# A change to a kernel

A Trainium2 kernel in raw Bass. Each change is traced through the code before it is run; then its result is given, and at the end why.

## The inputs

From the reference program:

~~~python
D_MODEL = 1024
BATCH = 1
SEQ = 256
DEPTH = 2
N_GROUPS = 4
GROUP_HEADS = 4
GROUP_WIDTH = D_MODEL // N_GROUPS
HEAD_DIM = GROUP_WIDTH // GROUP_HEADS
MIX_WIDTH = N_GROUPS * GROUP_WIDTH
CONV_WIDTH = 3
RWKV_DECAY_RANK = 64
RWKV_ICLR_RANK = 64
RWKV_GATE_RANK = 128
RWKV_GN_EPS = 64e-5
RET_CHUNK = 128
MLA_Q_RANK = 384
MLA_KV_RANK = 128
MLA_NOPE = 64
MLA_ROPE = 32
MLA_V = 64
ATTN_BLOCK = 128
D_FF = 2816
ROPE_BASE = 10000.0
NORM_EPS = 1e-6
MAX_POS_OFFSET = 4096
IN_SPLITS = (
    GROUP_WIDTH, GROUP_WIDTH, GROUP_WIDTH,
    GROUP_WIDTH, GROUP_WIDTH, GROUP_WIDTH,
    RWKV_DECAY_RANK, RWKV_DECAY_RANK,
    RWKV_ICLR_RANK, RWKV_ICLR_RANK,
    RWKV_GATE_RANK,
    GROUP_WIDTH, GROUP_WIDTH, GROUP_WIDTH, GROUP_WIDTH,
    MLA_Q_RANK, MLA_KV_RANK + MLA_ROPE,
)
IN_WIDTH = sum(IN_SPLITS)
N_MIXERS = 2
N_POOL_LAYERS = (DEPTH + 1) // 2
N_DN_LAYERS = DEPTH // 2
RMS_EPS = 1e-6
POOL_WINDOWS = (2, 4, 8, 16)
POOL_GROUPS = len(POOL_WINDOWS)
DN_CONV = 4
def setup_inputs(seed=0):
    out = dict(first_inputs(seed))
    for name, value in second_inputs(seed + 1).items():
        if name != "x":
            out[name + "_2"] = value
    return out
def setup_inputs(seed=0):
    import zlib
    import numpy as np
    out = dict(_drawn_inputs(seed))
    spreads = {}
    factors = {'rwkv_w2_f': 22.199,
     'rwkv_w2_b': 8.0,
     'rwkv_a2_b': 2.682,
     'rwkv_k_k': 87.629,
     'rwkv_lnx_b': 5.166,
     'ret_gn_g': 3.316,
     'mla_q_a_norm': 8.0,
     'mla_kv_a_norm': 4.969,
     'moe_router_b_2': 5.485,
     'rwkv_k_a': 2.718,
     'rwkv_lnx_g': 2.687}
    for name, (base, spread) in spreads.items():
        noise = np.random.default_rng([zlib.crc32(name.encode()), seed]).standard_normal(out[name].shape)
        drawn = base * np.exp(spread * noise) if base else spread * noise
        out[name] = __import__('jax').numpy.asarray(drawn.astype(out[name].dtype))
    for name, factor in factors.items():
        out[name] = (out[name] * factor).astype(out[name].dtype)
    return out
~~~

## The kernel

This version passes the check below. Parts that the changes do not touch are left out, as marked.

~~~python
from contextlib import ExitStack
import numpy as np
import concourse.bass as bass
from concourse import mybir
F32 = mybir.dt.float32
F32R = mybir.dt.float32r
BF16 = mybir.dt.bfloat16
I32 = mybir.dt.int32
U32 = mybir.dt.uint32
ALU = mybir.AluOpType
ACT = mybir.ActivationFunctionType
AX = mybir.AxisListType
P = 128
D = 1024
C = D // P
S = 256
TT = S // P
DEPTH = 2
# ... lines 19 to 21 left out
FG = FF // GW
EG = EF // GW
E = 8
IN_W = 3488
TILE = C * GW
RAW = 6
SPLIT = 3
FAR = 6
EPS = 1e-6
HALF = 512
LAYER_VECS = [("ffn1_norm", 8), ("mix_norm", 8), ("ffn2_norm", 8), ("conv_w", 6), ("rwkv_w0_f", 2),
              ("rwkv_w0_b", 2), ("rwkv_a0_f", 2), ("rwkv_a0_b", 2), ("rwkv_k_k", 2), ("rwkv_k_a", 2),
              ("rwkv_r_k", 2), ("rwkv_lnx_g", 2), ("rwkv_lnx_b", 2), ("ret_gn_g", 2),
              ("mla_q_a_norm", 3), ("mla_kv_a_norm", 1)]
LV = {}
# ... lines 37 to 40 left out
NLV = _at
SECOND_VECS = [("final_norm", 8), ("norm_mix_g_2", 16), ("norm_ffn_g_2", 16), ("dn_norm_g_2", 1), ("dn_conv_w_2", 96)]
SV = {}
_at = 0
for _name, _n in SECOND_VECS:
    SV[_name] = _at
    _at += _n
NSV = _at
CONST = {}
_cw = 0
for _name, _n in [("ident", 128), ("small", 16), ("ones", 128), ("bdones", 128), ("stack", 64), ("low64", 6 * 64), ("up64", 6 * 64), ("strict_low64", 64), ("strict_up64", 64),
# ... lines 52 to 56 left out
SMALL = {"eps": 0, "gn_eps": 1, "half_pi": 2, "nope": 3, "zero": 4, "one": 5}
def constants():
# ... lines 59 to 64 left out
    put("ident", np.eye(P))
# ... lines 66 to 102 left out
    sm[:, SMALL["one"]] = 1.0
    put("small", sm)
    return c
def vectors(inputs):
    rows = [np.asarray(inputs[name])[l].reshape(n, P) for l in range(DEPTH) for name, n in LAYER_VECS]
# ... lines 108 to 114 left out
def pool_bands():
    t = np.arange(S)
    bands = np.zeros((P, 4, BAND_W), np.float32)
    for g, width in enumerate((2, 4, 8, 16)):
# ... lines 119 to 123 left out
FLAGS = ["arrived", "consts", "x_in", "vecs", "x_part", "sq_part", "mean", "root", "y_part", "scaled", "transposed", "norm_hi", "row_made", "row_taken",
         "xt_ready", "pos_in", "angles", "decay_in", "grow_in", "x_out"]
# ... lines 126 to 130 left out
               "rk_eMK", "rk_X", "rk_Xsb", "rk_wu", "rk_wsb", "rk_usb", "rk_h", "rk_gp", "rk_gsb", "rk_s",
               "rk_ssb", "rk_prodd", "rk_bonus", "rk_y", "rk_dev", "rk_sqd", "rk_yn", "rk_yT"]
SOLVE_FLAGS = ["sol_T0", "sol_T1", "sol_TT0", "sol_TT1", "sol_y0", "sol_y1", "sol_ysb0", "sol_ysb1", "sol_z0", "sol_z1"]
SECOND_FLAGS = ["pooled", "pool_u0", "pool_u", "pool_m", "pool_hi", "pool_w", "pool_r", "x_final", "narrow_in", "narrow_hi", "narrow_lo", "narrow_sum", "narrow_row", "narrow_done", "dn_z0", "dn_z", "dn_sp", "dn_tap", "dn_gc", "dn_eg",
# ... lines 135 to 141 stand in the diff
APART = ("rwkv", "dn_in", "dn_core")
SECOND_PLAN = ['pool', 'ffn3', 'dn_in', 'dn_core', 'dn_out', 'route', 'moe', 'final2']
def build(nc, a, out):
    with ExitStack() as ctx:
# ... lines 146 to 151 left out
        vec = sb("vec", [P, DEPTH * NLV + NSV])
        raw = sb("raw", [P, RAW, TILE])
        whi = sb("whi", [P, SPLIT, TILE], F32R)
        wlo = sb("wlo", [P, SPLIT, TILE], F32R)
        xboth = sb("xboth", [P, C, 2, S], F32R)
        xhi, xlo = xboth[:, :, 0, :], xboth[:, :, 1, :]
        hhi = sb("hhi", [P, 2, 2, S], F32R)
        hlo = sb("hlo", [P, 2, 2, S], F32R)
        work = sb("work", [P, WORK])
        U = sb("U", [P, 32, S])
        rope = sb("rope", [P, 4, S])
# ... lines 163 to 165 left out
        tiny = sb("tiny", [P, 128])
        dn_tiny = sb("dn_tiny", [P, 288])
        dn_rows = sb("dn_rows", [P, 16])
        nar = sb("nar", [P, C * 16])
# ... lines 170 to 172 left out
        idx_u = sb("idx_u", [P, TT, E], U32)
        zero = sb("zero", [P, HALF], BF16)
        ps = ctx.enter_context(nc.psum_tensor("ps", [P, 8, HALF], F32))
        def const(name, lo=0, n=None, p=P):
            s, w = CONST[name]
            return con[0:p, s + lo:s + lo + (w if n is None else n)]
        def small(name, p=P):
            return const("small", SMALL[name], 1, p)
# ... lines 181 to 186 left out
        far_landed = [sem(f"far_landed{i}") for i in range(FAR)]
        far_free = [sem(f"far_free{i}") for i in range(FAR)]
# ... lines 189 to 211 left out
        def take(eng, s, n=1):
            eng.wait_ge(s, n)
            eng.sem_clear(s)
# ... lines 215 to 217 left out
        def section_end_pool(pool):
            pool.wait_ge(f["arrived"], 3)
            pool.sem_clear(flag_range)
            for k in go.values():
                pool.sem_inc(k, 1)
        def raw_slot(n):
            return raw[:, n % RAW, :], raw_landed[n % RAW], raw_free[n % RAW]
        def load_tile(sp, n, src, slot_of=raw_slot):
            buf, landed, free_ = slot_of(n)
            take(sp, free_)
            sp.dma_start(buf[:, 0:src.shape[1] * src.shape[2]]
                         .rearrange("p (c f) -> p c f", c=src.shape[1]), src).then_inc(landed, 16)
        def load_apart(sp, n, src):
            take(sp, raw_free[n % RAW])
            dst = raw[:, n % RAW, :].rearrange("p (c a f) -> p c a f", c=C, a=2)
            for i in range(2):
                sp.dma_start(dst[:, :, i, :], src[:, :, 3 * i * P:(3 * i + 1) * P]).then_inc(raw_landed[n % RAW], 16)
        def cols(w, row0, col0, width=GW, blocks=C):
            return w[bass.ds(row0, blocks * P), bass.ds(col0, width)].rearrange("(c p) f -> p c f", p=P)
        def split_hi(act, n, width=TILE, landed=16, slot_of=raw_slot):
            buf, here, _ = slot_of(n)
            act.wait_ge(here, landed)
            act.sem_clear(here)
            act.copy(whi[:, n % SPLIT, 0:width], buf[:, 0:width]).then_inc(hi_ready[n % RAW], 1)
        def split_lo(dve, n, width=TILE, slot_of=raw_slot):
            buf, _, free_ = slot_of(n)
            dve.tensor_tensor(wlo[:, n % SPLIT, 0:width], buf[:, 0:width], whi[:, n % SPLIT, 0:width],
                              ALU.subtract).then_inc(split_ready[n % SPLIT], 1)
# ... lines 246 to 261 left out
        PARTS = [(t, s) for t in range(TT) for s in range(2)]
        def x_half(t, s):
            return x[:, t, s * HALF:(s + 1) * HALF]
        def squares_scalar(act, scratch=work[:, WORK - HALF:WORK]):
            act.activation(tiny[:, 72:73], small("one"), ACT.Sqrt)
            for i, (t, s) in enumerate(PARTS):
                act.wait_ge(f["x_part"], i + 1)
                if i == len(PARTS) - 1:
                    act.sem_clear(f["x_part"])
                act.activation(scratch, x_half(t, s), ACT.Square, scale=1.0 / 32,
                               accum_out=tiny[:, i:i + 1])
                act.drain().then_inc(f["sq_part"], 1)
                if i >= 2:
                    act.wait_ge(f["mean"], i - 1)
                    if i == len(PARTS) - 1:
                        act.sem_clear(f["mean"])
                    act.activation(tiny[:, 2 + i + 6:2 + i + 7], tiny[:, 2 + i:2 + i + 1], ACT.Sqrt).then_inc(f["root"], 1)
        def norm_scalar(act, gain, first, scratch=work[:, WORK - HALF:WORK]):
            squares_scalar(act, scratch)
            for c in range(C):
                act.wait_ge(f["transposed"], c + 1)
                if c == C - 1:
                    act.sem_clear(f["transposed"])
                act.activation(xhi[:, c, :], turned_x(c, first), ACT.Copy, scale=gain(c)).then_inc(f["norm_hi"], 1)
        def mean_vector(dve, t):
            dve.wait_ge(f["sq_part"], 2 * t + 2)
            if t == TT - 1:
                dve.sem_clear(f["sq_part"])
            dve.tensor_scalar(tiny[:, 4 + t:5 + t], tiny[:, 2 * t:2 * t + 1], tiny[:, 2 * t + 1:2 * t + 2], EPS,
                              ALU.add, ALU.add).then_inc(f["mean"], 1)
        def rstd_vector(dve, t):
            if t == TT - 1:
                mean_vector(dve, t)
            dve.wait_ge(f["root"], t + 1)
            if t == TT - 1:
                dve.sem_clear(f["root"])
            dve.reciprocal(tiny[:, 6 + t:7 + t], tiny[:, 10 + t:11 + t])
            dve.drain()
        def scale_vector(dve):
            for t in range(TT):
                rstd_vector(dve, t)
                dve.tensor_scalar(turn[:, t, :], const("ident"), tiny[:, 6 + t:7 + t], None,
                                  ALU.mult).then_inc(f["scaled"], 1)
        def norm_vector(dve, gain, first):
            scale_vector(dve)
            for c in range(C):
                dve.wait_ge(f["norm_hi"], c + 1)
                if c == C - 1:
                    dve.sem_clear(f["norm_hi"])
                dve.scalar_tensor_tensor(out=xlo[:, c, :], in0=turned_x(c, first), scalar=gain(c), in1=xhi[:, c, :],
                                         op0=ALU.mult, op1=ALU.subtract).then_inc(f["xt_ready"], 1)
        BY_HALF = [(t, s) for s in range(2) for t in range(TT)]
        def squares_of(act, order, i, flag="x_part"):
            t, s = order[i]
            act.wait_ge(f[flag], i + 1)
            act.activation(work[:, WORK - HALF:WORK], x_half(t, s), ACT.Square, scale=1.0 / 32,
                           accum_out=tiny[:, 2 * t + s:2 * t + s + 1])
            act.drain().then_inc(f["sq_part"], 1)
        def means_vector(dve):
            take(dve, f["sq_part"], len(PARTS))
            dve.tensor_tensor(tiny[:, 4:4 + TT], tiny[:, 0:2 * TT:2], tiny[:, 1:2 * TT:2], ALU.add).then_inc(f["mean"], 1)
        def roots_of(act):
            take(act, f["mean"])
            act.activation(tiny[:, 10:10 + TT], tiny[:, 4:4 + TT], ACT.Sqrt, bias=small("eps")).then_inc(f["root"], 1)
        def enter_scalar(act, gain, order=PARTS, splits=None):
# ... lines 327 to 331 left out
            for s in range(2):
                act.wait_ge(f["transposed"], s + 1)
                if s == 1:
                    act.sem_clear(f["transposed"])
                for c in range(4 * s, 4 * s + 4):
                    act.activation(xhi[:, c, :], turned_x(c, FFN_BANK), ACT.Copy, scale=gain(c)).then_inc(f["norm_hi"], 1)
# ... lines 338 to 345 left out
        def enter_vector(dve, gain, splits=None):
            for c in range(C):
# ... lines 348 to 350 left out
                if c == C - 1:
                    dve.sem_clear(f["norm_hi"])
                dve.scalar_tensor_tensor(out=xlo[:, c, :], in0=turned_x(c, FFN_BANK), scalar=gain(c), in1=xhi[:, c, :],
                                         op0=ALU.mult, op1=ALU.subtract).then_inc(f["xt_ready"], 1)
# ... lines 355 to 360 left out
        def factor_vector(dve, scale):
            for t in range(TT):
                dve.tensor_scalar(turn[:, t, :], const("ident"), tiny[:, 6 + t:7 + t], None, ALU.mult)
            dve.tensor_scalar(tiny[:, 12:12 + TT], tiny[:, 6:6 + TT], scale, None, ALU.mult)
            dve.drain().then_inc(f["scaled"], 1)
        def enter_tensor(pe, order=PARTS):
            def turn_block(t, c):
                return pe.transpose(turned_x(c, FFN_BANK)[:, t * P:(t + 1) * P], x[:, t, c * P:(c + 1) * P], const("ident"))
            def turn_blocks(*blocks):
                for t, c in blocks:
                    tr = turn_block(t, c)
                return tr
            first, second = [(0, c) for c in range(4)], [(1, c) for c in range(4)]
            pe.wait_ge(f["x_part"], 1)
            turn_blocks(*first)
            pe.wait_ge(f["x_part"], 2)
            if order is PARTS:
                turn_blocks((0, 4), (0, 5))
                pe.wait_ge(f["x_part"], 3)
                turn_blocks(*second).then_inc(f["transposed"], 1)
                pe.wait_ge(f["x_part"], 4)
                rest = [(0, 6), (0, 7)]
            else:
                turn_blocks(*second).then_inc(f["transposed"], 1)
                pe.wait_ge(f["x_part"], 3)
                turn_blocks((0, 4), (0, 5), (0, 6))
                pe.wait_ge(f["x_part"], 4)
                rest = [(0, 7)]
            turn_blocks(*rest, *((1, c) for c in range(4, 8))).then_inc(f["transposed"], 1)
        def row_tensor(pe):
            take(pe, f["scaled"])
            pe.sem_clear(f["x_part"])
# ... lines 393 to 402 left out
        def norm_tensor(pe, first):
            for t in range(TT):
                pe.wait_ge(f["scaled"], t + 1)
                if t == TT - 1:
                    pe.sem_clear(f["scaled"])
                for c in range(C):
                    mm = pe.matmul(turned_x(c, first)[:, t * P:(t + 1) * P], x[:, t, c * P:(c + 1) * P], turn[:, t, :],
                                   start=True, stop=True)
                    if t == TT - 1:
                        mm.then_inc(f["transposed"], 1)
        def wait_xt(pe, c):
            pe.wait_ge(f["xt_ready"], c + 1)
            if c == C - 1:
                pe.sem_clear(f["xt_ready"])
        FFN_BANK = 4
# ... lines 418 to 420 left out
        def refill_scalar(act, n):
            take(act, tile_done[(n - 1) % SPLIT])
            split_hi(act, n - 1 + SPLIT)
# ... lines 424 to 504 left out
        def ffn_scalar(act, n, groups):
            def gate(m, q):
                take(act, tile_done[m % SPLIT])
                act.copy(two(sil[:, q, :]), two_parts(GATE_BANK)[1]).then_inc(gate_copied, 1)
                split_hi(act, m + SPLIT)
                take(act, gate_summed)
                act.activation(sil[:, q, :], sil[:, q, :], ACT.Silu)
# ... lines 512 to 561 left out
        def add_y(dve, scale, after_first=lambda: None, mean_ahead=False):
# ... lines 563 to 594 left out
                    dve.sem_inc(f["x_part"], 1)
# ... lines 596 to 619 left out
        def second_vec(name, first=0):
            at = DEPTH * NLV + SV[name] + first
            return lambda c: vec[:, at + c:at + c + 1]
# ... lines 623 to 684 left out
        def project_scalar(act, n, total, dst, width=lambda j: TILE, ahead=lambda j: None):
# ... lines 686 to 691 left out
        def project_vector(dve, n, total, dst, rows=lambda j: slice(0, P), width=lambda j: TILE, ahead=lambda j: None):
# ... lines 693 to 698 left out
        def add_out(part, name, row0=lambda l: l * D, early=lambda act: None, mean_ahead=False, begin=lambda dve: None):
            tiles = C // 2
            def stream(sp, n, l):
                for j in range(tiles):
                    load_tile(sp, n + j, cols(w[name], row0(l) + 2 * j * P, 0, D, 2))
                return n + tiles
            def tensor(pe, n, l):
                for j in range(tiles):
                    down(pe, n + j, tuple([h[:, 2 * j + b, :] for b in range(2)] for h in (xhi, xlo)), TT,
                         j == tiles - 1, fresh=(j == 0))
                return n + tiles
            def scalar(act, n, l):
                early(act)
                for j in range(tiles - 1):
                    refill_scalar(act, n + j + 1)
                return n + tiles
            def vector(dve, n, l):
                begin(dve)
                for j in range(tiles - 1):
                    refill_vector(dve, n + j + 1)
                add_y(dve, 1.0, mean_ahead=mean_ahead)
                return n + tiles
            STREAM[part], TENSOR[part], VECTOR[part], SCALAR[part] = stream, tensor, vector, scalar
# ... lines 722 to 735 left out
        QD = 96
# ... lines 737 to 749 left out
        def halves_of(bank, n=2, r=slice(0, P)):
            return ps[r, bank:bank + n, :].rearrange("p k (b t) -> p (k b) t", b=2)
        def half_of(bank, i, r=slice(0, P)):
# ... lines 753 to 845 left out
        def mla_turn_tensor(pe):
            for h in range(4):
# ... lines 848 to 850 left out
                for k in range(TT):
                    for t in range(TT):
                        tr = pe.transpose(ps[:, 3 + h, k * S + t * P:k * S + (t + 1) * P],
# ... lines 854 to 892 left out
        def mix_in_scalar(act, n, l):
# ... lines 894 to 898 left out
            for p, j in enumerate(IN_ORDER):
# ... lines 900 to 916 left out
                elif p == 9:
                    act.wait_ge(f["mla_max"], 1)
                    for h in range(4):
                        for t in range(TT):
                            i = 2 * h + t
                            e = act.activation(probs[:, h, t, :], half_of(3 + h, t), ACT.Exp, bias=tiny[:, 16 + i:17 + i],
                                               scale=QD ** -0.5, accum_out=tiny[:, 24 + i:25 + i])
# ... lines 924 to 944 left out
        def mla_norm_vector(dve):
# ... lines 946 to 948 left out
            for c in range(4):
                gain = layer_vec("mla_q_a_norm")(c) if c < 3 else layer_vec("mla_kv_a_norm")(0)
                st = dve.scalar_tensor_tensor(out=U[:, U_QA + c, :], in0=U[:, U_QA + c, :], scalar=gain,
# ... lines 952 to 1074 left out
        def four(bank):
            return ps[:, bank, :].rearrange("p (c m) -> p c m", c=4)
# ... lines 1077 to 1126 left out
        U_flat = U.rearrange("p b t -> p (b t)")
# ... lines 1128 to 1161 left out
        MASKS = (("low64", "up64", "strict_up64", "incl_up64"), ("up64", "low64", "strict_low64", "incl_low64"))
# ... lines 1163 to 1179 left out
        def rk_scalar(act, n, l):
# ... lines 1181 to 1220 left out
            act.activation(tiny[:, 56:64], tiny[:, 48:56], ACT.Sqrt, bias=small("gn_eps"),
                           scale=1.0 / 64).then_inc(f["rk_std"], 1)
# ... lines 1223 to 1421 left out
        def rk_evacuate_vector(dve, d):
            lo, up, strict, incl = MASKS[d]
# ... lines 1424 to 1435 left out
        def rk_state_vector(dve, d, k):
            c = RANK[d][k]
            dve.wait_ge(f["rk_s"], 2 * (k - 1) + d + 1)
            for b in range(2):
                st = dve.scalar_tensor_tensor(out=rk_S[d][:, k - 1, b, :], in0=ps[:, H_BANK[d], (2 * (k - 1) + b) * 64:(2 * (k - 1) + b + 1) * 64],
# ... lines 1441 to 1456 left out
        def rk_vector(dve, n, l):
# ... lines 1458 to 1477 left out
            for b in range(2):
                st = dve.scalar_tensor_tensor(out=by_pair(rk_prod)[:, b, :], in0=U[:, U_R + b, :],
# ... lines 1480 to 1614 left out
            pe.sem_clear(f["x_part"])
# ... lines 1616 to 1627 left out
        def pool_scalar(act, n, l):
            def hi(g):
# ... lines 1630 to 1640 left out
            for p in range(POOL_TILES):
                m = n + p
                take(act, tile_done[m % SPLIT])
                act.activation(pool_u[:, p % 2, 0, :], ps[:, pool_bank(p, 0), 0:GW], ACT.Copy,
                               scale=pool_r[:, 0:1]).then_inc(f["pool_u0"], 1)
# ... lines 1646 to 1653 left out
        def pool_vector(dve, n, l):
            def lo(g):
                hi, lo_ = pool_parts(g)
# ... lines 1657 to 1663 left out
                dve.tensor_tensor(x_half(t, s), ps[:, 2 * t + s, :], x_half(t, s), ALU.add).then_inc(f["x_part"], 1)
# ... lines 1665 to 1699 left out
        NH = 8
# ... lines 1701 to 1725 left out
        dn_sq, dn_on = dn_W, th_in(work[:, 0:2048])
        dn_out = work[:, 2048:4096].rearrange("p (h t) -> p h t", h=NH)
# ... lines 1728 to 1731 left out
        def per_token(col, t, lo=0, n=NH, m=P):
# ... lines 1733 to 1741 left out
        def dn_norm_small_scalar(act, src, cols_n):
            act.wait_ge(f["narrow_in"], 16)
            act.copy(nar_hi[:, 0:C * cols_n], nar[:, 0:C * cols_n]).then_inc(f["narrow_hi"], 1)
        def narrow_vector(dve, cols_n):
            dve.wait_ge(f["narrow_hi"], 1)
            dve.tensor_tensor(nar_lo[:, 0:C * cols_n], nar[:, 0:C * cols_n], nar_hi[:, 0:C * cols_n],
                              ALU.subtract).then_inc(f["narrow_lo"], 1)
        def narrow_tensor(pe, cols_n):
            pe.wait_ge(f["narrow_lo"], 1)
            for c in range(C):
                for k, (wn, part) in enumerate(((nar_hi, 0), (nar_lo, 0), (nar_hi, 1))):
                    mm = pe.matmul(ps[0:cols_n, 7, 0:S], wn[:, c * cols_n:(c + 1) * cols_n], (xhi, xlo)[part][:, c, :],
                                   start=(c == 0 and k == 0), stop=(c == C - 1 and k == 2))
            mm.then_inc(f["narrow_sum"], 1)
        def narrow_row_vector(dve, cols_n):
            dve.wait_ge(f["narrow_sum"], 1)
            dve.tensor_copy(nar_row[0:cols_n, :], ps[0:cols_n, 7, 0:S]).then_inc(f["narrow_row"], 1)
        def narrow_turn_tensor(pe, cols_n):
            pe.wait_ge(f["narrow_row"], 1)
            for t in range(TT):
                tr = pe.transpose(ps[:, 6, t * cols_n:(t + 1) * cols_n], nar_row[0:cols_n, t * P:(t + 1) * P],
                                  const("ident", p=cols_n, n=cols_n))
            tr.then_inc(f["narrow_done"], 1)
# ... lines 1765 to 1827 left out
        def dn_in_scalar(act, n, l):
# ... lines 1829 to 1841 left out
            for j in range(DN_TILES):
# ... lines 1843 to 1877 left out
                for b in range(2):
                    if j < DN_CONV:
                        tap = act.activation(dn_pre[j % 2][:, b, :], dn_bank(m, b), ACT.Copy,
                                             scale=second_vec("dn_conv_w_2")(72 + 2 * j + b))
# ... lines 1882 to 1888 left out
        def dn_in_vector(dve, n, l):
# ... lines 1890 to 1893 left out
            for j in range(DN_TILES):
                if j == 1:
                    narrow_row_vector(dve, 16)
                elif j == 4:
                    dve.wait_ge(f["vecs"], 32)
# ... lines 1899 to 1908 left out
                elif j == 10:
                    dve.wait_ge(f["dn_eg"], 1)
                    dve.tensor_tensor(dn_tail, ps[:, 6, 16:32].rearrange("p (t h) -> p t h", t=TT), dn_gc,
                                      ALU.subtract).then_inc(f["dn_tail"], 1)
# ... lines 1913 to 1947 left out
                if j < DN_CONV:
                    dve.wait_ge(f["dn_tap"], j + 1)
                    for k in (2, 1, 0):
                        for b in range(2):
                            st = 3 - k
                            dst = dn_pre[j % 2][:, b, st:S]
# ... lines 1954 to 1961 left out
        def dn_turn_tensor(pe, round_, src, t):
            if round_:
                pe.wait_ge(f["dn_taken"], round_)
            for h in range(NH):
                tr = pe.transpose(ps[:, 6 + h // 4, (h % 4) * P:(h % 4 + 1) * P], U[:, src + h, t * P:(t + 1) * P],
                                  const("ident"))
            tr.then_inc(f["dn_turned"], 1)
        def dn_core_tensor(pe):
# ... lines 1970 to 2011 left out
            def read_out(c, h, bank_):
                t, r = c // 2, HALVES[c % 2]
                dst = ps[:, bank_, h * 64:(h + 1) * 64]
# ... lines 2015 to 2025 left out
            for h in range(NH):
                one, two_ = read_out(1, h, 4)
# ... lines 2028 to 2062 left out
            for t in range(TT):
                pe.wait_ge(f["dn_on"], t + 1)
                for h in range(NH):
                    tr = pe.transpose(ps[:, (6, 0)[t] + h // 4, (h % 4) * P:(h % 4 + 1) * P], dn_on[:, t, h, :],
                                      const("ident"))
                tr.then_inc(f["dn_oT"], 1)
# ... lines 2069 to 2071 left out
        def dn_out_tensor(pe, t, bank):
# ... lines 2073 to 2086 left out
            mm.then_inc(f["dn_o"], 1)
        def dn_core_scalar(act):
            def take_turned(round_, t, *pairs):
                act.wait_ge(f["dn_turned"], round_)
                for h in range(NH):
                    for dst, col in pairs:
                        st = act.activation(dst[:, t, h, :], ps[:, 6 + h // 4, (h % 4) * P:(h % 4 + 1) * P], ACT.Copy,
                                            scale=col[:, t, h:h + 1])
                st.then_inc(f["dn_taken"], 1)
            take_turned(1, 0, (dn_v, dn_vs))
            for t in range(TT):
                act.wait_ge(f["dn_Lt"], t + 1)
                act.copy(dn_LT[t], bank(4 + t)).then_inc(f["dn_LTs"], 1)
# ... lines 2100 to 2104 left out
            for t in range(TT):
                act.wait_ge(f["dn_w"], t + 1)
                act.activation(dn_W[:, t], wide_two((6, 0)[t]), ACT.Copy, scale=-1.0).then_inc(f["dn_ws"], 1)
            for c in (1, 2):
                act.wait_ge(f["dn_a"], c)
                act.copy(dn_A[:, c - 1], wide_two((6, 0)[c - 1])).then_inc(f["dn_as"], 1)
            for t in range(TT):
                act.wait_ge(f["dn_o"], t + 1)
                act.activation(dn_sq[:, t], wide_two((4, 2)[t]), ACT.Square).then_inc(f["dn_sqd"], 1)
            act.wait_ge(f["dn_om"], 2)
            act.activation(dn_ms, dn_tmp, ACT.Sqrt, bias=small("eps"), scale=1.0 / P).then_inc(f["dn_or"], 1)
            for t in range(TT):
                for q in range(2):
                    act.wait_ge(f["dn_om2"], 2 * t + q + 1)
                    act.copy(xhi[:, 4 * q:4 * q + 4, t * P:(t + 1) * P],
                             dn_out[:, 4 * q:4 * q + 4, t * P:(t + 1) * P]).then_inc(f["dn_hi"], 1)
        def dn_core_vector(dve):
# ... lines 2122 to 2158 left out
            for t in range(TT):
                dve.wait_ge(f["dn_sqd"], t + 1)
                dve.tensor_reduce(dn_tmp[:, t], dn_sq[:, t], AX.X, ALU.add)
                d_()
                dve.tensor_tensor(dn_tmp[:, t], dn_tmp[:, t], dn_rqq[:, t], ALU.mult).then_inc(f["dn_om"], 1)
            dve.wait_ge(f["dn_or"], 1)
# ... lines 2165 to 2168 left out
            for t in range(TT):
                dve.tensor_tensor(dn_on[:, t], wide_two((4, 2)[t]), per_token(dn_ms, t), ALU.mult).then_inc(f["dn_on"], 1)
            for t in range(TT):
                dve.wait_ge(f["dn_oT"], t + 1)
                tk = slice(t * P, (t + 1) * P)
                for q in range(2):
                    dve.scalar_tensor_tensor(out=dn_out[:, 4 * q:4 * q + 4, tk], in0=wide_one((6, 0)[t] + q),
                                             scalar=second_vec("dn_norm_g_2")(0),
                                             in1=U[:, DN_Z + 4 * q:DN_Z + 4 * q + 4, tk], op0=ALU.mult,
                                             op1=ALU.mult).then_inc(f["dn_om2"], 1)
            for t in range(TT):
                tk = slice(t * P, (t + 1) * P)
                for q in range(2):
                    dve.wait_ge(f["dn_hi"], 2 * t + q + 1)
                    dve.tensor_tensor(xlo[:, 4 * q:4 * q + 4, tk], dn_out[:, 4 * q:4 * q + 4, tk],
                                      xhi[:, 4 * q:4 * q + 4, tk], ALU.subtract)
        TOP = 2
        OVER = 3
# ... lines 2187 to 2194 stand in the diff
            at = m_at[0]
            m_at[0] += n
            v = work[:, at:at + n]
            return v.rearrange("p (t e) -> p t e", t=TT) if dims else v
# ... lines 2199 to 2202 left out
        logit = mt(16, 1)
# ... lines 2204 to 2208 left out
        sel = mt(16, 1)
# ... lines 2210 to 2217 left out
        hot_o = mt(8 * OVER).rearrange("p (k e) -> p k e", k=OVER)
        mtmp = mt(8)
        bias_r = mt(8)
        ids_f = mt(16)
# ... lines 2222 to 2227 stand in the diff
        def moe_slots(n):
            def slot_of(m):
                s = (m - n) % RING
                if s < RAW:
                    return raw_slot(n + s)
                return far[s - RAW], far_landed[s - RAW], far_free[s - RAW]
            return slot_of
        def open_far(dve):
# ... lines 2236 to 2246 stand in the diff
            pe.matmul(ps[:, 0, 8:16], const("ones"), sel[:, 0, :], start=False, stop=True)
            pe.matmul(ps[:, 1, 0:8], const("ones"), sel[:, 0, :], start=True, stop=False)
            pe.matmul(ps[:, 1, 0:8], const("ones"), sel[:, 1, :], start=False, stop=True).then_inc(f["ranks"], 1)
            return n
        def route_loads(act):
            act.dma_start(nar[:, 0:C * E].rearrange("p (c f) -> p c f", c=C),
# ... lines 2253 to 2288 stand in the diff
            d_()
            for t in range(TT):
                dve.max_index(idx_u[:, t, :], tops[:, t, :], logit[:, t, :])
            dve.tensor_tensor(wts[:, :, 1:2], tops[:, :, 1:2], tops[:, :, 0:1], ALU.subtract)
            d_().then_inc(f["top"], 1)
            dve.tensor_copy(idx_f, idx_u[:, :, :])
            d_()
            for t in range(TT):
                io = const("iota", 0, E)
# ... lines 2298 to 2300 left out
            dve.tensor_tensor(sel, hot1, hot2, ALU.add).then_inc(f["sel"], 1)
            dve.wait_ge(f["top_exp"], 1)
# ... lines 2303 to 2313 left out
            dve.wait_ge(f["ranks"], 1)
            dve.scalar_tensor_tensor(out=hot1, in0=ps[:, 0, 0:16].rearrange("p (t e) -> p t e", t=TT), scalar=1.0,
                                     in1=sel, op0=ALU.add, op1=ALU.mult)
            dve.tensor_scalar(over, ps[:, 1, 0:8], float(P), None, ALU.is_gt)
            d_()
            dve.tensor_scalar(slot_t[:, :, 0:E], hot1, -1.0, None, ALU.add)
# ... lines 2320 to 2322 left out
            d_().then_inc(f["picked"], 1)
# ... lines 2324 to 2348 left out
        def xhalf(q):
            return slice(q * P, (q + 1) * P)
# ... lines 2351 to 2390 left out
        def moe_tensor(pe, n, l):
# ... lines 2392 to 2397 left out
            def lower(m):
                if m not in first_tiles:
                    take_split(pe, m)
                    pe.sem_clear(hi_ready[m % RAW])
            def by_token(m, dst, q, part_ready=lambda k: None):
                for k in range(2):
                    part_ready(k)
                    upper(m + k)
                    for c in range(C // 2):
                        for part in (xhi, xlo):
                            pe.matmul(dst, part[:, k * C // 2 + c, xhalf(q)], whi[:, (m + k) % SPLIT, c * EW:(c + 1) * EW],
                                      start=(k == 0 and c == 0 and part is xhi), stop=False)
                    lower(m + k)
                    for c in range(C // 2):
                        mm = pe.matmul(dst, xhi[:, k * C // 2 + c, xhalf(q)], wlo[:, (m + k) % SPLIT, c * EW:(c + 1) * EW],
                                       start=False, stop=(k == 1 and c == C // 2 - 1))
                    mm.then_inc(tile_done[(m + k) % SPLIT], 1)
            def gate(m, g, q):
                by_token(m, ps[:, 4, :], q)
            def up(m, g, q):
                by_token(m, ps[:, 6, :], q)
            def turn():
                take(pe, hid_made)
                for b in range(4):
                    tr = pe.transpose(ps[:, 2, b * P:(b + 1) * P], hid[:, b * P:(b + 1) * P], const("ident"))
                tr.then_inc(hid_turned, 1)
# ... lines 2424 to 2445 left out
            def turn_pick(bank):
                take(pe, f["picked"])
                for t in range(TT):
                    tr = pe.transpose(ps[:, bank, t * P:(t + 1) * P], gpick[:, t, :], const("ident"))
                tr.then_inc(f["pick_turned"], 1)
            def gather(bank, b):
                for c in range(4 * b, 4 * b + 4):
                    for t in range(TT):
                        mm = pe.matmul(ps[:, bank, (c % 4) * P:(c % 4 + 1) * P], moe_x[:, t, c * P:(c + 1) * P],
                                       pick[:, t, :], start=(t == 0), stop=(t == TT - 1))
                return mm
            def item(m, q, last=False):
                for g in range(1, EN):
                    G = q * EN + g
                    gate(m, G, q)
# ... lines 2461 to 2475 left out
                    elif g == 4 and not last:
                        gather(7, 0).then_inc(f["gathered"], 1)
                    elif g == 5 and not last:
                        take(pe, f["bank_read"])
                        gather(3, 1).then_inc(f["gathered"], 1)
                    m += 6
                return m
            def between(m, q):
                G = (q + 1) * EN
                take(pe, f["xt_ready"])
                gate(m, G, 1 - q)
                turn()
# ... lines 2488 to 2498 stand in the diff
            with long_loop(pe, pairs):
                for q in range(2):
                    between(item(n + q * ITEM_TILES, q), q)
            between(item(n, 0), 0)
# ... lines 2503 to 2511 left out
        def moe_scalar(act, n, l):
# ... lines 2513 to 2520 left out
                act.activation(sil[:, g % 2, :], ps[:, 4, :], ACT.Silu)
                split_hi(act, m + 1 + SPLIT, slot_of=slot_of)
            def turned(g):
# ... lines 2524 to 2530 stand in the diff
            def item(m, q, end, last=False):
                for g in range(1, EN):
                    G = q * EN + g
                    gated(m, G, end)
                    if g == 4:
                        take(act, f["pick_turned"])
                        act.copy(gpick_t, ps[:, 5, 0:2 * P])
                    turned(G - 1)
                    if g == 5 and not last:
                        take(act, f["gathered"])
                        gather_hi(7, 0, 1 - q).then_inc(f["gather_hi"], 1)
                    elif g == 6 and not last:
                        take(act, f["gathered"])
                        gather_hi(3, 1, 1 - q).then_inc(f["gather_hi"], 1)
# ... lines 2545 to 2548 left out
            def between(m, q, end):
                G = (q + 1) * EN
                gated(m, G, end)
                turned(G - 1)
# ... lines 2553 to 2562 stand in the diff
            next_split(n + 3, open_end)
            n += 4
            pairs = act.value_load(ids[0:1, 12:13], min_val=E // 2 - 1, max_val=SLOTS // 2 - 1)
            with long_loop(act, pairs):
# ... lines 2567 to 2574 left out
        def moe_vector(dve, n, l):
# ... lines 2576 to 2582 left out
            def turned(g):
                take(dve, hid_hi)
                dve.tensor_tensor(hl[:, g % 2], ps[:, 2, :].rearrange("p (k t) -> p k t", t=P), hh[:, g % 2],
                                  ALU.subtract).then_inc(hid_ready[0], 1)
            def make_gpick(i):
                for t in range(TT):
                    dve.tensor_scalar(gpick[:, t, :], const("iota"), slot_t[:, t, bass.ds(i, 1)],
                                      gate_t[:, t, bass.ds(i, 1)], ALU.is_equal, ALU.mult)
            def add_back(bank, t, s):
# ... lines 2592 to 2599 stand in the diff
                    G = q * EN + g
                    refill(m, end)
                    if g == 2:
                        take(dve, f["back"])
# ... lines 2604 to 2611 left out
                    elif g == 5 and not last:
                        take(dve, f["gather_hi"])
                        gather_lo(7, 0, 1 - q)
                    elif g == 6 and not last:
                        take(dve, f["gather_hi"])
                        gather_lo(3, 1, 1 - q).then_inc(f["xt_ready"], 1)
# ... lines 2618 to 2620 left out
                    if g == 1:
# ... lines 2622 to 2624 left out
                        dve.drain().then_inc(f["picked"], 1)
# ... lines 2626 to 2638 left out
                refill(m + 3, end)
                make_hid(G)
                refill(m + 4, end)
                refill(m + 5, end)
# ... lines 2643 to 2652 stand in the diff
            make_hid(0)
            n += 4
            pairs = dve.value_load(ids[0:1, 12:13], min_val=E // 2 - 1, max_val=SLOTS // 2 - 1)
            with long_loop(dve, pairs) as j:
# ... lines 2657 to 2663 left out
            for t in range(TT):
                for s in range(2):
                    if (t, s) == PARTS[-1]:
                        mean_vector(dve, 0)
                    add_back(4 + 2 * t + s, t, s).then_inc(f["x_part"], 1)
# ... lines 2669 to 2671 left out
        w = {k: flat2(a[k]) for k in ("ffn1_w_gate", "ffn1_w_up", "ffn1_w_down", "ffn2_w_gate", "ffn2_w_up",
                                      "ffn2_w_down", "w_in", "w_out", "ffn_w_gate_2", "ffn_w_up_2",
                                      "ffn_w_down_2", "pool_w_in_2", "dn_w_in_2", "dn_w_out_2")}
        STREAM, TENSOR, VECTOR, SCALAR, POOL = {}, {}, {}, {}, {}
        def add_ffn(part, gain, names, scale, in_layers, order=PARTS, mean_ahead=False):
# ... lines 2677 to 2704 left out
        def add_final(part, then):
            grow = final_row
            def scalar(act, n, l):
                squares_scalar(act, moe_scratch)
# ... lines 2709 to 2711 left out
            def vector(dve, n, l):
                for t in range(TT):
                    rstd_vector(dve, t)
                take(dve, f["grow_in"], 16)
                for t in range(TT):
                    for s in range(2):
                        if then == "x_part" and (t, s) == PARTS[-1]:
                            mean_vector(dve, 0)
                        dve.scalar_tensor_tensor(out=x_half(t, s), in0=x_half(t, s), scalar=tiny[:, 6 + t:7 + t],
# ... lines 2721 to 2736 left out
                return go_on
            STREAM[part] = lambda sp, n, l: n
            TENSOR[part], VECTOR[part], SCALAR[part], POOL[part] = wrap(tensor), wrap(vector), wrap(scalar), wrap(pool)
        STREAM["pool"], TENSOR["pool"], VECTOR["pool"], SCALAR["pool"] = pool_stream, pool_tensor, pool_vector, pool_scalar
# ... lines 2741 to 2747 stand in the diff
        block = ctx.enter_context(nc.Block())
        @block.sync
        def _(sp):
            start_sync(sp)
            n = 0
            for l in range(DEPTH):
# ... lines 2754 to 2762 left out
        def run(eng, name, table, start):
            start(eng)
            n = 0
            for l in range(DEPTH):
# ... lines 2767 to 2821 left out
~~~

## The check

Each version is built for the chip and then run in the instruction-level simulator with its race detector on. The run must end, and the outputs must be finite and agree with the reference within bounds. A version can fail by a data race, a semaphore race, a deadlock, NaN or inf, wrong values, a read of memory that it has not written, or a refusal by the build. The simulator fills memory that was never written with NaN and refuses most reads of bytes that still belong to an earlier tile.

## Change 1, to the kernel above

~~~diff
--- before.py
+++ after.py
@@ -135,7 +135,7 @@
                 "dn_tail", "dn_conv", "dn_silu", "dn_sq", "dn_ss", "dn_rt", "dn_gr", "dn_unit", "dn_turned",
                 "dn_taken", "dn_diag", "dn_spread", "dn_gram", "dn_L", "dn_Lt", "dn_LTs", "dn_qks", "dn_qkt", "dn_qkTs",
                 "dn_dec", "dn_exp", "dn_w", "dn_u", "dn_ws", "dn_us", "dn_a", "dn_as", "dn_r", "dn_rs", "dn_s",
-                "dn_o", "dn_sqd", "dn_on", "dn_oT", "dn_om", "dn_om2", "dn_or", "dn_hi", "sel", "ranks", "top", "top_exp", "picked", "pick_turned", "gathered", "gather_hi",
+                "dn_o", "dn_sqd", "dn_on", "dn_oT", "dn_om", "dn_om2", "dn_or", "dn_hi", "sel", "ranks", "top", "top_exp", "picked", "pick_turned", "gathered", "gather_hi", "turned_act", "moe_x",
                 "bank_read", "y_made", "y_taken", "back"]
 WORK = 10368
 LAYER_PLAN = ['ffn1', 'mix_in', 'rwkv', 'out', 'ffn2']
@@ -2187,8 +2187,7 @@
         ITEMS = E + OVER
         SLOTS = ITEMS + ITEMS % 2
         moe_x = xs
-        moe_row = rope.rearrange("p a b -> p (a b)")
-        ye = moe_row
+        ye = rope.rearrange("p a b -> p (a b)")
         moe_scratch = sil[:, 0, :]
         m0 = 3584
         def mt(n, *dims):
@@ -2222,6 +2221,10 @@
         final_row = mt(D)
         FAR_AT = WORK - 2 * TILE
         assert m_at[0] <= FAR_AT
+        turned_tok = [v.rearrange("p (c t) -> p c t", c=C) for v in (ye, work[:, 512:1536])]
+        nar_gain = nar[:, C * E:2 * C * E]
+        moe_gain = second_vec("norm_ffn_g_2", C)
+        moe_gains = vec[:, DEPTH * NLV + SV["norm_ffn_g_2"] + C:DEPTH * NLV + SV["norm_ffn_g_2"] + 2 * C]
         far = ([U_flat[:, i * TILE:(i + 1) * TILE] for i in range(4)]
                + [work[:, FAR_AT + i * TILE:FAR_AT + (i + 1) * TILE] for i in range(2)])
         RING = RAW + FAR
@@ -2236,11 +2239,21 @@
             for i in range(FAR):
                 dve.sem_inc(far_free[i], 1)
         def route_tensor(pe, n, l):
-            norm_tensor(pe, FFN_BANK)
-            for c in range(C):
-                wait_xt(pe, c)
-            narrow_tensor(pe, 8)
-            narrow_turn_tensor(pe, 8)
+            for i, (t, s) in enumerate(PARTS):
+                pe.wait_ge(f["x_part"], i + 1)
+                for c in range(4 * s, 4 * s + 4):
+                    tr = pe.transpose(ps[:, 4 + i, (c % 4) * P:(c % 4 + 1) * P], x[:, t, c * P:(c + 1) * P], const("ident"))
+                tr.then_inc(f["transposed"], 1)
+            for t in range(TT):
+                if t == 0:
+                    take(pe, f["turned_act"], 2)
+                    pe.wait_ge(f["narrow_lo"], 1)
+                else:
+                    take(pe, f["xt_ready"], 2)
+                for c in range(C):
+                    mm = pe.matmul(ps[:, 2 + t, 0:E], turned_tok[t][:, c, :],
+                                   nar_gain[:, c * E:(c + 1) * E], start=(c == 0), stop=(c == C - 1))
+                mm.then_inc(f["narrow_done"], 1)
             pe.wait_ge(f["sel"], 1)
             pe.matmul(ps[:, 0, 0:8], const("tri"), sel[:, 0, :], start=True, stop=True)
             pe.matmul(ps[:, 0, 8:16], const("tri"), sel[:, 1, :], start=True, stop=False)
@@ -2253,36 +2266,60 @@
                           flat2(a["moe_router_w_2"]).rearrange("(c p) f -> p c f", p=P)).then_inc(f["narrow_in"], 16)
             act.dma_start(bias_r, a["moe_router_b_2"].rearrange("o e -> (o e)").partition_broadcast(P)) \
                .then_inc(f["vecs"], 16)
-            act.dma_start(moe_row, a["norm_ffn_g_2"][1, :].partition_broadcast(P)).then_inc(f["vecs"], 16)
+        def turned_part(i):
+            t, s = PARTS[i]
+            return turned_tok[t][:, 4 * s:4 * s + 4, :], four(4 + i)
         def route_scalar(act, n, l):
-            norm_scalar(act, second_vec("norm_ffn_g_2", C), FFN_BANK, moe_scratch)
+            act.activation(tiny[:, 72:73], small("one"), ACT.Sqrt)
+            for i, (t, s) in enumerate(PARTS):
+                act.wait_ge(f["x_part"], i + 1)
+                act.activation(moe_scratch, x_half(t, s), ACT.Square, scale=1.0 / 32, accum_out=tiny[:, i:i + 1])
+                act.drain().then_inc(f["sq_part"], 1)
+                if i < 2:
+                    act.wait_ge(f["transposed"], i + 1)
+                    act.copy(*turned_part(i)).then_inc(f["turned_act"], 1)
+            for t in range(TT):
+                act.wait_ge(f["mean"], t + 1)
+                act.activation(tiny[:, 10 + t:11 + t], tiny[:, 4 + t:5 + t], ACT.Sqrt).then_inc(f["root"], 1)
+            act.sem_clear(f["mean"])
+            for t in range(TT):
+                act.wait_ge(f["scaled"], t + 1)
+                act.activation(moe_x[:, t, :], x[:, t, :], ACT.Copy, scale=tiny[:, 6 + t:7 + t]).then_inc(f["moe_x"], 1)
+            act.sem_clear(f["scaled"])
             act.dma_start(final_row, a["final_norm_g_2"].partition_broadcast(P)).then_inc(f["grow_in"], 16)
-            dn_norm_small_scalar(act, None, E)
-            refill_scalar(act, n)
             act.wait_ge(f["top"], 1)
             act.activation(wts[:, :, 0:1], wts[:, :, 1:2], ACT.Exp).then_inc(f["top_exp"], 1)
+            refill_scalar(act, n)
             return n
         def make_pick(dve, dst, i):
             for t in range(TT):
                 dve.tensor_scalar(dst[:, t, :], const("iota"), slot_t[:, t, bass.ds(i, 1)], None, ALU.is_equal)
         def route_vector(dve, n, l):
             d_ = dve.drain
-            norm_vector(dve, second_vec("norm_ffn_g_2", C), FFN_BANK)
-            narrow_vector(dve, E)
-            dve.wait_ge(f["vecs"], 32)
-            for t in range(TT):
-                dve.scalar_tensor_tensor(out=moe_x[:, t, :], in0=x[:, t, :], scalar=tiny[:, 6 + t:7 + t], in1=moe_row,
-                                         op0=ALU.mult, op1=ALU.mult)
-            narrow_row_vector(dve, E)
+            dve.wait_ge(f["narrow_in"], 16)
+            dve.tensor_tensor(nar_gain.rearrange("p (c e) -> p c e", c=C), nar[:, 0:C * E].rearrange("p (c e) -> p c e", c=C),
+                              moe_gains.unsqueeze(2).to_broadcast([P, C, E]), ALU.mult).then_inc(f["narrow_lo"], 1)
+            dve.wait_ge(f["transposed"], 3)
+            dve.tensor_copy(*turned_part(2)).then_inc(f["xt_ready"], 1)
+            mean_vector(dve, 0)
+            dve.wait_ge(f["transposed"], 4)
+            dve.tensor_copy(*turned_part(3)).then_inc(f["xt_ready"], 1)
+            for t in range(TT):
+                rstd_vector(dve, t)
+                dve.sem_inc(f["scaled"], 1)
+            dve.sem_clear(f["transposed"])
+            dve.sem_clear(f["x_part"])
             dve.memset(slot_t[:, :, ITEMS:SLOTS], -1.0)
             dve.memset(gate_t[:, :, ITEMS:SLOTS], 0.0)
             dve.memset(ids_f, 0.0)
             dve.tensor_copy(spare5[:, 32:40], const("iota", 0, E))
             d_()
             dve.tensor_copy(ids_f[:, 0:E], const("iota", 0, E))
-            dve.wait_ge(f["narrow_done"], 1)
-            dve.tensor_tensor(logit, ps[:, 6, 0:16].rearrange("p (t e) -> p t e", t=TT),
-                              bias_r.unsqueeze(1).to_broadcast([P, TT, E]), ALU.add)
+            dve.wait_ge(f["vecs"], 16)
+            for t in range(TT):
+                dve.wait_ge(f["narrow_done"], t + 1)
+                dve.scalar_tensor_tensor(out=logit[:, t, :], in0=ps[:, 2 + t, 0:E], scalar=tiny[:, 6 + t:7 + t],
+                                         in1=bias_r, op0=ALU.mult, op1=ALU.add)
             d_()
             for t in range(TT):
                 dve.max(tops[:, t, :], logit[:, t, :])
@@ -2488,11 +2525,14 @@
                 up(m + 2, G, 1 - q)
                 downs(m + 4, G - 1, True)
             take(pe, f["picked"])
+            pe.wait_ge(f["moe_x"], TT)
             for b in range(2):
-                mm = gather(2 + b, b)
-            mm.then_inc(f["gathered"], 1)
-            take(pe, f["xt_ready"])
-            gate(n, 0, 0)
+                gather(2 + b, b).then_inc(f["gathered"], 1)
+            def first_rows(k):
+                pe.wait_ge(f["xt_ready"], k + 1)
+                if k == 1:
+                    pe.sem_clear(f["xt_ready"])
+            by_token(n, ps[:, 4, :], 0, first_rows)
             up(n + 2, 0, 0)
             n += 4
             pairs = pe.value_load(ids[0:1, 12:13], min_val=E // 2 - 1, max_val=SLOTS // 2 - 1)
@@ -2524,7 +2564,9 @@
                 take(act, hid_turned)
                 act.copy(hh[:, g % 2], ps[:, 2, :].rearrange("p (k t) -> p k t", t=P)).then_inc(hid_hi, 1)
             def gather_hi(bank, b, q):
-                return act.copy(xhi[:, 4 * b:4 * b + 4, xhalf(q)], four(bank))
+                for c in range(4 * b, 4 * b + 4):
+                    hi = act.activation(xhi[:, c, xhalf(q)], four(bank)[:, c % 4, :], ACT.Copy, scale=moe_gain(c))
+                return hi
             def y_copy():
                 take(act, f["y_made"])
                 act.copy(ye, ps[:, 0:2, :].rearrange("p a b -> p (a b)")).then_inc(f["y_taken"], 1)
@@ -2553,10 +2595,10 @@
                 for k in range(2, 6):
                     next_split(m + k, end)
                 y_copy()
-            take(act, f["gathered"])
             for b in range(2):
-                hi = gather_hi(2 + b, b, 0)
-            hi.then_inc(f["gather_hi"], 1)
+                act.wait_ge(f["gathered"], b + 1)
+                gather_hi(2 + b, b, 0).then_inc(f["gather_hi"], 1)
+            act.sem_clear(f["gathered"])
             open_end = n + 10 * ITEM_TILES
             gated(n, 0, open_end)
             next_split(n + 2, open_end)
@@ -2592,8 +2634,10 @@
                 xv = x[:, t, s * HALF:(s + 1) * HALF]
                 return dve.tensor_tensor(xv, xv, ps[:, bank, :], ALU.add)
             def gather_lo(bank, b, q):
-                return dve.tensor_tensor(xlo[:, 4 * b:4 * b + 4, xhalf(q)], four(bank), xhi[:, 4 * b:4 * b + 4, xhalf(q)],
-                                         ALU.subtract)
+                for c in range(4 * b, 4 * b + 4):
+                    lo = dve.scalar_tensor_tensor(out=xlo[:, c, xhalf(q)], in0=four(bank)[:, c % 4, :], scalar=moe_gain(c),
+                                                  in1=xhi[:, c, xhalf(q)], op0=ALU.mult, op1=ALU.subtract)
+                return lo
             def item(m, q, i, end, last=False):
                 m += SPLIT
                 for g in range(1, EN):
@@ -2643,10 +2687,10 @@
             dve.memset(ye, 0.0)
             dve.memset(gpick_t, 0.0)
             dve.drain().then_inc(f["y_taken"], 1)
-            take(dve, f["gather_hi"])
             for b in range(2):
-                lo = gather_lo(2 + b, b, 0)
-            lo.then_inc(f["xt_ready"], 1)
+                dve.wait_ge(f["gather_hi"], b + 1)
+                gather_lo(2 + b, b, 0).then_inc(f["xt_ready"], 1)
+            dve.sem_clear(f["gather_hi"])
             open_end = n + 10 * ITEM_TILES
             for k in range(4):
                 refill(n + SPLIT + k, open_end)
@@ -2741,7 +2785,7 @@
         STREAM["dn_in"], TENSOR["dn_in"], VECTOR["dn_in"], SCALAR["dn_in"] = (dn_in_stream, dn_in_tensor, dn_in_vector,
                                                                               dn_in_scalar)
         add_mix("dn_core", dn_core_tensor, dn_core_vector, dn_core_scalar)
-        add_out("dn_out", "dn_w_out_2", lambda l: 0, route_loads, True, open_far)
+        add_out("dn_out", "dn_w_out_2", lambda l: 0, route_loads, False, open_far)
         STREAM["route"] = lambda sp, n, l: n
         TENSOR["route"], VECTOR["route"], SCALAR["route"] = route_tensor, route_vector, route_scalar
         STREAM["moe"], TENSOR["moe"], VECTOR["moe"], SCALAR["moe"] = moe_stream, moe_tensor, moe_vector, moe_scalar
~~~

### Trace

1. Hunks in order.
- Flags: adds "turned_act", "moe_x".
- `moe_row` dropped; `ye` is the rope view.
- New views: `turned_tok` (`ye`, `work[:, 512:1536]`, each [128, 8, 128]), `nar_gain = nar[:, 64:128]`, `moe_gain`, `moe_gains`.
- `route_tensor`: transposes into banks 4..7, router matmuls into banks 2, 3; x_part, transposed, turned_act, narrow_lo, xt_ready, narrow_done.
- `route_loads`: one "vecs" DMA fewer.
- `route_scalar`: own squares, copies of banks 4, 5, roots, `moe_x`; clears mean, scaled; `refill_scalar` moved last.
- `route_vector`: `nar_gain`, copies of banks 6, 7, rstd, clears transposed, x_part; logit from banks 2, 3.
- `moe_tensor`, `moe_scalar`, `moe_vector`: gathered, gather_hi, xt_ready counted per bank; gain applied in `gather_hi`, `gather_lo`.
- `add_out("dn_out")`: `mean_ahead` False.

2. x_part and transposed. TensorE and ScalarE both wait `x_part` ≥ 1..4. Is `dve.sem_clear(f["x_part"])` behind both last waits? VectorE has passed `transposed` ≥ 4, raised by the transposes behind TensorE's wait for 4, and `sq_part` ≥ 4 inside `rstd_vector(dve, 1)`, raised behind ScalarE's wait for 4. ScalarE's waits on `transposed` (1, 2) sit at i = 0, 1, before its fourth `sq_part` increment. Both clears follow every wait.

3. The transposes. Part i = 0: c = 0..3 into `ps[:, 4, 0:512]`; i = 1: c = 4..7, bank 5; i = 3: t = 1, bank 7. `turned_part(i)` copies `four(4 + i)` to blocks 4s..4s+3 of `turned_tok[t]`. ScalarE reads bank 4 while TensorE writes bank 5 or later; VectorE reads 6 and 7, after counts 3 and 4. No two engines meet in one bank. The body of `add_y`, and so which banks it reads, is left out.

4. mean, root, scaled. With `mean_ahead` False, `mean_vector(dve, 0)` runs in `route_vector`: waits `sq_part` ≥ 2, mean becomes 1. `rstd_vector(dve, 0)` waits root ≥ 1; ScalarE raises it after all four squares and mean ≥ 1. `rstd_vector(dve, 1)` waits `sq_part` ≥ 4, clears it, mean becomes 2, root becomes 2, cleared by VectorE. Is there a cycle? ScalarE's squares need only x_part and transposed, so none. `dve.sem_inc(f["scaled"], 1)` is a sequencer instruction; the Trainium skill, page "PSUM — Partial Sum Buffer", warns that such an increment is no completion signal unless a drain stands for it. `rstd_vector` ends in `dve.drain()`, so `tiny[:, 6 + t]` is written first. Columns 0..3, 4..5, 10..11, 6..7 match `mean_vector` and `rstd_vector`.

5. Router matmuls. t = 0: `take(pe, f["turned_act"], 2)` after two ScalarE copies; `narrow_lo` ≥ 1 covers `nar_gain`, which waits `narrow_in` ≥ 16 from the single DMA into `nar[:, 0:64]`. `nar` has 128 columns, so 64:128 fits. t = 1: `take(pe, f["xt_ready"], 2)` after two VectorE copies, leaving 0 for the moe part. lhsT [128, 128], rhs [128, 8], both fp32, out [128, 8]. Result is Σ x·g·W per token; times rstd plus `bias_r` equals the earlier logit. `vecs` ≥ 16 now matches the one remaining DMA. VectorE reads bank 2 while TensorE writes bank 3. The logit scalar `tiny[:, 6 + t]` is behind drains.

6. New buffers. `ye` is written by ScalarE, read by TensorE before `narrow_done`, and `dve.memset(ye, 0.0)` comes after VectorE passed `narrow_done` ≥ 2. `work[:, 512:1536]` overlaps `dn_on` (`work[:, 0:2048]`), read by transposes before `dn_oT`, which VectorE waited on in dn_core. `mt` starts at 3584. The places of `sil`, `hid`, `xs`, `pick` are left out.

7. `moe_x`. ScalarE writes it behind `scaled`; TensorE waits `moe_x` ≥ 2 before the first gather. Banks 2, 3 are overwritten by the gather only after `picked`, raised after the logit reads. VectorE next changes `x` in `add_back`, far behind `gather_hi`. `refill_scalar` moved behind `top_exp`: it takes `tile_done` of the last dn_out tile, raised before routing, so ScalarE does not stall in a cycle.

8. First gathers, ScalarE. `gathered` goes 1, 2, one per bank. `act.wait_ge(gathered, 1)`, four activations from bank 2, `gather_hi` 1; wait 2, bank 3, `gather_hi` 2; `act.sem_clear(f["gathered"])` follows its own wait for the last increment. The next increment is TensorE's at g == 4 of the first item, after takes of `hid_made` that depend on ScalarE's later Silu. The clear is ordered.

9. First gathers, VectorE. `gather_lo(2, 0, 0)` reads bank 2 after `gather_hi` ≥ 1, which hangs on the last of four activations, while ScalarE reads bank 3: different banks. It has one PSUM input, and `moe_gain(c)` is a [128, 1] pointer scalar in SBUF starting at partition 0. `dve.sem_clear(f["gather_hi"])` follows the wait for 2; the next increment is at g == 5. After the gather, partitions are features of block c, so `moe_gain(c)` = column C + c of `norm_ffn_g_2` is the right gain, and `xhi + xlo` keeps its earlier value.

10. `first_rows`. `by_token(n, ps[:, 4, :], 0, first_rows)`: k = 0 waits `xt_ready` ≥ 1 and reads `part[:, 0..3, 0:128]`, written by `gather_lo(2, 0, 0)` and the activations before it. k = 1 waits 2, clears, reads c = 4..7. Could the k = 0 matmuls into bank 4 meet a reader? Bank 4 was last read by ScalarE's copy, behind `turned_act`. Readers now are in bank 3. The next `xt_ready` increment is at g == 6; `take(pe, f["xt_ready"])` in `between` takes 1.

11. In-loop gathers. `gather_hi(7, 0, 1 - q)` and `gather_hi(3, 1, 1 - q)` became four instructions on disjoint columns, the increment on the last. The same page states that the ScalarE and VectorE queues are strict FIFO. `gather_lo(7, 0, ..)` carries no increment, and the `bank_read` increment lies in lines left out.

12. Removed blocks and their waits. `norm_tensor`, `norm_scalar`, `norm_vector` and the narrow helpers took scaled, transposed, norm_hi, xt_ready, narrow_hi, narrow_sum, narrow_row; their increments left with them. Their writes of `xhi`, `xlo` are gone, so half q = 1 holds dn_core's finite data until the in-loop gather rewrites it. Uncleared in the printed lines are, among others, `moe_x` (2), `narrow_lo` (1), `narrow_done` (2), none waited on again. "dn_in" is in `APART`, and the earlier code used the narrow flags uncleared in the same way; how sections end is left out. Two more semaphores are allocated; the total cannot be formed from the printed lines.

13. Weighing. No printed line gives a certain fault. Possible ones, in order: a race from an unseen overlap of `work[:, 512:1536]`, then a semaphore race at the clears in `route_vector`. The riskiest new access is the early read of `xhi`/`xlo` blocks 0..3 in the first gate, closed by `pe.wait_ge(f["xt_ready"], k + 1)`. The version is expected to pass.

Verdict before the run: it passes the check (chance of passing: 66 in 100).

### Result

The version passed the check. It also gave the right result on a Trainium2 chip.

## Why change 1 passed

A near version failed with a data race:

~~~text
PsumBankConflict: PSUM bank conflict (core 0): PE WRITE(ps) and the earlier Activation READ(ps) both use PSUM bank 4, partitions 0-31, and nothing orders them: the earlier instruction is Activation instruction #851 and engine PE is only synchronized with Activation instructions through #848.
Prior Instruction I-17079 : ACT TensorCopy wait:S[transposed]>=1 out=[dt.float32@work_set+6272:[[10368, 128], [256, 4], [1, 128]]] in=[dt.float32@ps_set+2048:[[4096, 128], [256, 4], [1, 128]]]  update:S[stage66]++1
[cut]
~~~

From that version to this one (the hunks that bear on the fault; 2 others are left out):

~~~diff
--- before.py
+++ after.py
@@ -2242,6 +2243,5 @@
                 pe.wait_ge(f["x_part"], i + 1)
                 for c in range(4 * s, 4 * s + 4):
-                    tr = pe.transpose(ps[:, 4 + c // 2, (c % 2) * S + t * P:(c % 2) * S + (t + 1) * P],
-                                      x[:, t, c * P:(c + 1) * P], const("ident"))
+                    tr = pe.transpose(ps[:, 4 + i, (c % 4) * P:(c % 4 + 1) * P], x[:, t, c * P:(c + 1) * P], const("ident"))
                 tr.then_inc(f["transposed"], 1)
             for t in range(TT):
@@ -2252,5 +2252,5 @@
                     take(pe, f["xt_ready"], 2)
                 for c in range(C):
-                    mm = pe.matmul(ps[:, 2, t * E:(t + 1) * E], turned_tok[:, c, t * P:(t + 1) * P],
+                    mm = pe.matmul(ps[:, 2 + t, 0:E], turned_tok[t][:, c, :],
                                    nar_gain[:, c * E:(c + 1) * E], start=(c == 0), stop=(c == C - 1))
                 mm.then_inc(f["narrow_done"], 1)
@@ -2269,7 +2269,5 @@
         def turned_part(i):
             t, s = PARTS[i]
-            src = ps[:, 4 + 2 * s:6 + 2 * s, :].rearrange("p b (c t) -> p b c t", c=2)[:, :, :, t * P:(t + 1) * P]
-            dst = turned_tok[:, 4 * s:4 * s + 4, t * P:(t + 1) * P].rearrange("p (b c) t -> p b c t", b=2)
-            return dst, src
+            return turned_tok[t][:, 4 * s:4 * s + 4, :], four(4 + i)
         def route_scalar(act, n, l):
             act.activation(tiny[:, 72:73], small("one"), ACT.Sqrt)
@@ -2321,5 +2319,5 @@
             for t in range(TT):
                 dve.wait_ge(f["narrow_done"], t + 1)
-                dve.scalar_tensor_tensor(out=logit[:, t, :], in0=ps[:, 2, t * E:(t + 1) * E], scalar=tiny[:, 6 + t:7 + t],
+                dve.scalar_tensor_tensor(out=logit[:, t, :], in0=ps[:, 2 + t, 0:E], scalar=tiny[:, 6 + t:7 + t],
                                          in1=bias_r, op0=ALU.mult, op1=ALU.add)
             d_()
~~~

The weakest place is the PSUM layout of the new transposes in `route_tensor`. TensorE moves from part to part on `x_part` alone, while ScalarE copies a finished part out after `transposed` ≥ 1. No semaphore holds TensorE back until that copy ends, so only the bank index keeps them apart. `ps[:, 4 + i, ...]` gives each part a whole bank, and `four(4 + i)` reads that bank only: ScalarE reads 4 and 5, VectorE 6 and 7, each after its last write.

The near version wrote `ps[:, 4 + c // 2, ...]`. Part 0 (t = 0, c = 0..3) and part 2 (t = 1, c = 0..3) both land in banks 4 and 5, in different columns. The message names the copy with `wait:S[transposed]>=1`, reading `ps_set+2048`, which is 4 × 512, bank 4. The PE write is not named in the printed message. By the diff, part 1 writes banks 6 and 7, so the next write into bank 4 is the first transpose of part 2, and `turned_act` is taken only after all four parts.

The rule is in the message and in the Trainium skill, page "PSUM — Partial Sum Buffer": two engines in one bank and quadrant collide even on disjoint columns. The router outputs `ps[:, 2 + t, 0:E]` are split by the same rule; the near version shared bank 2, but its message reports bank 4 only, so a failure in bank 2 is not shown.

The trace in hindsight. The forecast was right, and step 3 decided it: one bank per part, each read after its own `transposed` count. Step 5 made the same check for banks 2 and 3. 

Steps 3, 6, 11 and 12 rested on left-out lines: the banks `add_y` reads, the places of `sil`, `hid`, `xs` and `pick`, the `bank_read` increment and the section ends. Step 12 also leaned on what the earlier code did. The pass with the race detector on settles these doubts for the check, including the overlap of `work[:, 512:1536]`, the clears in `route_vector` and the semaphore total.

To carry over. When a change lets ScalarE or VectorE copy a part out of PSUM while TensorE writes the next parts, list the bank each part writes and each copy reads. A bank and quadrant shared by an early copy and a later write need a wait from the reader back to TensorE, even when the columns differ.
